# A change to a kernel

A Trainium2 kernel in raw Bass for eight cores. Each change is traced through the code before it is run; then its result is given, and at the end why.

## The inputs

From the reference program:

~~~python
D_MODEL = 1024
BATCH = 16
SEQ = 2048
DEPTH = 1
Q_BLOCK = 128
SB_HEADS = 16
SB_HEAD_DIM = 64
SB_WIDTH = SB_HEADS * SB_HEAD_DIM
CV_WIDTH = D_MODEL
CV_KERNEL = 31
LN_EPS = 1e-5
DEEPNORM_ALPHA = (2.0 * DEPTH) ** 0.25
DEEPNORM_BETA = (8.0 * DEPTH) ** -0.25
SPLIT_SIZES = (SB_WIDTH, SB_WIDTH, SB_WIDTH, SB_WIDTH, CV_WIDTH, CV_WIDTH, CV_WIDTH, D_MODEL, D_MODEL)
IN_WIDTH = sum(SPLIT_SIZES)
SPLIT_POINTS = tuple(int(i) for i in np.cumsum(SPLIT_SIZES)[:-1])
def setup_inputs(seed: int = 0) -> dict:
    key = jax.random.key(seed)
    ks = jax.random.split(key, 14)
    n = lambda kk, shape: jax.random.normal(kk, shape, dtype=jnp.float32)
    x = n(ks[0], (BATCH, SEQ, D_MODEL))
    ln_in_g = 1.0 + 0.02 * n(ks[1], (D_MODEL,))
    ln_in_b = 0.02 * n(ks[2], (D_MODEL,))
    w_in = n(ks[3], (DEPTH, D_MODEL, IN_WIDTH)) * D_MODEL ** -0.5
    w_sb_proj = n(ks[4], (DEPTH, SB_WIDTH, D_MODEL)) * (SB_WIDTH ** -0.5) * DEEPNORM_BETA
    conv_w = n(ks[5], (DEPTH, CV_KERNEL, CV_WIDTH)) * CV_KERNEL ** -0.5
    conv_b = 0.02 * n(ks[6], (DEPTH, CV_WIDTH))
    conv_ln_g = 1.0 + 0.02 * n(ks[7], (DEPTH, CV_WIDTH))
    conv_ln_b = 0.02 * n(ks[8], (DEPTH, CV_WIDTH))
    w_cv_proj = n(ks[9], (DEPTH, CV_WIDTH, D_MODEL)) * (CV_WIDTH ** -0.5) * DEEPNORM_BETA
    w_out = n(ks[10], (DEPTH, D_MODEL, D_MODEL)) * (D_MODEL ** -0.5) * DEEPNORM_BETA
    ln_post_g = 1.0 + 0.02 * n(ks[11], (DEPTH, D_MODEL))
    ln_post_b = 0.02 * n(ks[12], (DEPTH, D_MODEL))
    return {"x": x, "ln_in_g": ln_in_g, "ln_in_b": ln_in_b, "w_in": w_in,
            "w_sb_proj": w_sb_proj, "conv_w": conv_w, "conv_b": conv_b,
            "conv_ln_g": conv_ln_g, "conv_ln_b": conv_ln_b, "w_cv_proj": w_cv_proj,
            "w_out": w_out, "ln_post_g": ln_post_g, "ln_post_b": ln_post_b}
~~~

## The kernel

This version passes the check below. Parts that the changes do not touch are left out, as marked.

~~~python
import numpy as np
from contextlib import ExitStack
import concourse.bass as bass
import concourse.mybir as mybir
from concourse.bass_utils import run_bass_kernel_spmd
F32 = mybir.dt.float32
BF16 = mybir.dt.bfloat16
AF = mybir.ActivationFunctionType
ALU = mybir.AluOpType
S = 2048
D = 1024
NB = 16
NCH = 8
# ... lines 14 to 17 left out
def rev_free(ap):
    a = [list(d) for d in ap.ap]
    step, n = a[-1]
# ... lines 21 to 26 stand in the diff
LAG_T, LAG_PV = 4, 5
ITEMS = [(c, qb, hh) for c in range(NCH) for qb in range(NB) for hh in range(2)]
NI = len(ITEMS)
PROJ = [(gi, t4) for gi in range(3) for t4 in range(4)]
W_SEQ = 88
PAIRS = [(c, t4) for c in range(NCH) for t4 in range(4)]
# ... lines 33 to 46 left out
        for c, g4 in PAIRS:
            tiles.append(((s, "v", c, g4), "A" if (c + g4) % 2 == 0 else "D", c))
        for gi, t4 in PROJ:
# ... lines 50 to 54 left out
        for c, t4 in PAIRS:
            tiles.append(((s, "sg", c, t4), "A", 32 + 2 * c))
# ... lines 57 to 60 left out
                    tiles.append(((s, "uv", c + 1, t4), "D", 50 + 2 * c))
# ... lines 62 to 64 left out
                    tiles.append(((s, "cv", c, t4), "A", None))
        for c, t4 in PAIRS:
            tiles.append(((s, "zz", c, t4), "A", 64 + c))
        for c, t4 in PAIRS:
            tiles.append(((s, "pg", c, t4), "A", 72 + 2 * c))
            tiles.append(((s, "py", c, t4), "D", 73 + 2 * c))
        for tb in range(NB):
# ... lines 72 to 74 left out
ACC, OUT, EVA, EVD, W_LAST = {}, {}, {}, {}, {}
for key_, eng_, w_ in tile_plan():
    ACC[key_] = len(ACC) + 1
    OUT[key_] = eng_
    if eng_ == "A" or key_[1] == "z":
        EVA[key_] = len(EVA) + 1
    if eng_ == "D":
        EVD[key_] = len(EVD) + 1
    if w_ is not None:
        W_LAST[key_[0] * W_SEQ + w_] = ACC[key_]
EV = {"A": EVA, "D": EVD}
GRP_END, QK_END = [], []
# ... lines 87 to 94 stand in the diff
    ln_in_g = nc.dram_tensor("ln_in_g", [D], F32, kind="ExternalInput").ap()
    ln_in_b = nc.dram_tensor("ln_in_b", [D], F32, kind="ExternalInput").ap()
    w_in = nc.dram_tensor("w_in", [D, 9 * D], F32, kind="ExternalInput").ap()
# ... lines 98 to 101 left out
    cln_b = nc.dram_tensor("conv_ln_b", [D], F32, kind="ExternalInput").ap()
    w_cv = nc.dram_tensor("w_cv_proj", [D, D], F32, kind="ExternalInput").ap()
    w_out = nc.dram_tensor("w_out", [D, D], F32, kind="ExternalInput").ap()
# ... lines 105 to 110 stand in the diff
            return E(nc.sbuf_tensor(name, shape, dt))
# ... lines 112 to 122 stand in the diff
        ws = [sb("ws%d" % i, [128, NCH * 128], BF16) for i in range(NWS)]
        sg = [sb("sg%d" % i, [128, 512], F32) for i in range(2)]
        st6 = [sb("st6_%d" % i, [128, 12], F32) for i in range(10)]
# ... lines 126 to 132 stand in the diff
                return U[:, off // 2: off // 2 + nelem]
            return U[:, off // 2: off // 2 + 2 * nelem].bitcast(F32)
        lg = [E(nc.psum_tensor("lg%d" % i, [128, 1024], F32)) for i in range(2)]
        pt = [E(nc.psum_tensor("pt%d" % i, [128, 1024], BF16)) for i in range(2)]
        po = [E(nc.psum_tensor("po%d" % i, [128, 512], F32)) for i in range(2)]
        PP = [lg[0][:, 0:512], lg[0][:, 512:1024], lg[1][:, 0:512], lg[1][:, 512:1024],
              po[0][:, :], po[1][:, :]]
        hT3 = hT[:, :].rearrange("p (c t) -> p c t", c=NCH)
        vrev3 = R1[:, :].rearrange("p (b f) -> p b f", b=NB)
        m1T3 = R1[:, :].rearrange("p (c t) -> p c t", c=NCH)
# ... lines 143 to 154 stand in the diff
        g_in = uview(43008, 1024, F32)
        b_in = uview(47104, 1024, F32)
        qT = [uview(i * 4096, S, BF16) for i in range(2)]
        kT = [uview(8192 + i * 4096, S, BF16) for i in range(2)]
        szT = [uview(16384 + i * 4096, S, BF16) for i in range(2)]
# ... lines 160 to 173 stand in the diff
        fxt = [uview(49152 + i * 4096, 1024, F32) for i in range(FXT)]
        ft1 = [R1[:, i * 2048:(i + 1) * 2048].bitcast(F32) for i in range(8)] + \
              [R2[:, i * 2048:(i + 1) * 2048].bitcast(F32) for i in range(8)]
# ... lines 177 to 181 left out
        s_iota = sem("s_iota")
        s_const = sem("s_const")
        s_ident = sem("s_ident")
# ... lines 185 to 190 stand in the diff
        s_mv = sem("s_mv")
        s_sqrt = sem("s_sqrt")
# ... lines 193 to 198 left out
        s_ht = sem("s_ht")
        s_w = [sem("s_w%d" % i) for i in range(NWS)]
# ... lines 201 to 207 stand in the diff
        s_qk = sem("s_qk")
        s_sig = sem("s_sig")
# ... lines 210 to 212 left out
        s_wT = sem("s_wT")
        s_pv = sem("s_pv")
# ... lines 215 to 223 stand in the diff
        s_var = sem("s_var")
        s_vsq = sem("s_vsq")
        s_rs6 = sem("s_rs6")
        s_z0 = sem("s_z0")
        s_z1 = sem("s_z1")
# ... lines 229 to 235 stand in the diff
        s_fmv = sem("s_fmv")
        s_fsq = sem("s_fsq")
# ... lines 238 to 252 left out
        def barrier(e, k):
            e.drain().then_inc(s_bar, 1)
            e.wait_ge(s_bar, 5 * k)
# ... lines 256 to 275 left out
        def w_load(e, i):
            if i >= NWS:
                e.wait_ge(s_acc, W_LAST[i - NWS])
            e.dma_start(out=ws3[i % NWS], in_=w_spec(i).rearrange("(k p) n -> p k n", p=128)).then_inc(s_w[i % NWS], 16)
# ... lines 280 to 282 left out
        def sp_prog(e):
# ... lines 284 to 287 left out
            for s in range(NSEQ):
                bk = 1 + 8 * s
                e.dma_start(out=g_in, in_=ln_in_g.partition_broadcast(128)).then_inc(s_gb, 16)
                e.dma_start(out=b_in, in_=ln_in_b.partition_broadcast(128)).then_inc(s_gb, 16)
                for tb in range(NB):
                    g = s * NB + tb
                    if g >= NXT:
# ... lines 295 to 302 stand in the diff
                    if k < NB:
                        g = s * NB + k
# ... lines 305 to 308 left out
                    if 0 <= k - 14 < NB:
                        tb = k - 14
                        e.wait_ge(s_f2ab, s * NB + tb + 1)
                        e.dma_start(out=y_d[s, tb * 128:(tb + 1) * 128, :], in_=ft1[tb]).then_inc(s_y, 16)
                e.wait_ge(s_y, 16 * NB * (s + 1))
                barrier(e, bk + 8)
# ... lines 315 to 323 stand in the diff
                bk = 1 + 8 * s
                w0 = W_SEQ * s
                e.wait_ge(s_gb, 96 * s + 32)
                for tb in range(NB):
                    g = s * NB + tb
                    e.wait_ge(s_mg, g + 1)
                    if g >= NHB:
# ... lines 331 to 338 stand in the diff
                    w_load(e, w0 + i)
                barrier(e, bk + 2)
# ... lines 341 to 343 left out
                for n in range(NI):
# ... lines 345 to 354 left out
                    e.tensor_tensor(out=wb[g % NWB][:, 0:L], in0=PiX[g % NPIX][:, 0:L],
                                    in1=PiX[g % NPIX][:, 1:L + 1], op=ALU.subtract).then_inc(s_sub, 1)
                barrier(e, bk + 3)
                for i in range(16):
# ... lines 359 to 389 stand in the diff
                for j, (c, t4) in enumerate(PAIRS):
                    if t4 == 0:
# ... lines 392 to 401 stand in the diff
                e.wait_ge(s_gb, 96 * s + 96)
                for k in range(NB + 14):
                    if 0 <= k - 6 < NB:
                        tb = k - 6
                        e.wait_ge(s_fmg, s * NB + tb + 1)
                        e.tensor_tensor(out=ft1[tb], in0=ft1[tb], in1=fb_in, op=ALU.add).then_inc(s_fab, 1)
                    if 0 <= k - 13 < NB:
                        tb = k - 13
                        e.wait_ge(s_f2mg, s * NB + tb + 1)
                        e.tensor_tensor(out=ft1[tb], in0=ft1[tb], in1=fb_po, op=ALU.add).then_inc(s_f2ab, 1)
                barrier(e, bk + 8)
        def pe_gemm(e, key, acc, wt, rhs3, t4):
            for kc in range(NCH):
                ins = e.matmul(out=acc, lhsT=wt[:, kc, :], rhs=rhs3[:, kc, t4 * 512:(t4 + 1) * 512],
                               start=(kc == 0), stop=(kc == NCH - 1))
            ins.then_inc(s_acc, 1)
# ... lines 418 to 432 stand in the diff
            nqk = 0
            grp = [0, 0]
            for s in range(NSEQ):
                bk = 1 + 8 * s
                w0 = W_SEQ * s
                for tb in range(NB):
                    g = s * NB + tb
                    b = tb % 2
                    e.wait_ge(s_hb, g + 1)
                    if g >= 2:
# ... lines 443 to 449 stand in the diff
                    wt = w_wait(e, w0 + c)
                    acc = PP[j % 6]
                    if j >= 6:
                        bank_wait(e, (s, "v") + PAIRS[j - 6])
                    for j4 in range(4):
                        tb_ = g4 * 4 + j4
                        for kc in range(NCH):
                            ins = e.matmul(out=acc[:, j4 * 128:(j4 + 1) * 128], lhsT=hT3[:, kc, tb_ * 128:(tb_ + 1) * 128],
# ... lines 458 to 467 left out
                def pe_proj(c, gi, t4):
                    wt = w_wait(e, w0 + 8 + 3 * c + gi)
                    slot_wait()
# ... lines 471 to 477 stand in the diff
                    if n < NI:
# ... lines 479 to 506 left out
                    if 0 <= n - LAG_T < NI:
# ... lines 508 to 510 left out
                        for gr in range(groups_of(i)):
                            G = grp[0]
# ... lines 513 to 520 left out
                    if 0 <= n - LAG_PV < NI:
# ... lines 522 to 527 left out
                        for gr in range(groups_of(i)):
                            G = grp[1]
# ... lines 530 to 551 left out
                def bank(key):
                    if len(banks) >= 6:
                        bank_wait(e, banks[-6])
                    banks.append(key)
                    return PP[(len(banks) - 1) % 6]
                e.wait_ge(s_upad, 2 * s + 2)
                for c in range(-1, NCH):
                    if c + 1 < NCH:
                        wv_ = w_wait(e, w0 + 50 + 2 * c)
                        wg = w_wait(e, w0 + 51 + 2 * c)
                        for t4 in range(4):
# ... lines 563 to 597 stand in the diff
                        bank_wait(e, (s, "zz") + PAIRS[j - 4])
                    pe_gemm(e, (s, "zz", c, t4), PP[j % 4], wz, hT3, t4)
                barrier(e, bk + 6)
                for j, (c, t4) in enumerate(PAIRS):
                    wg = w_wait(e, w0 + 72 + 2 * c)
                    wy = w_wait(e, w0 + 73 + 2 * c)
# ... lines 604 to 620 left out
        def act_prog(e):
# ... lines 622 to 624 left out
            for s in range(NSEQ):
                bk = 1 + 8 * s
                e.wait_ge(s_const, 2)
                for k in range(NB + 8):
                    if 0 <= k - 2 < NB:
                        g = s * NB + k - 2
                        e.wait_ge(s_mv, g + 1)
                        e.activation(out=rstd[g % NST][:, :], in_=mv[g % NST][:, 1:2], func=AF.Sqrt,
                                     bias=epsb[:, :], scale=1.0).then_inc(s_sqrt, 1)
                    if 0 <= k - 4 < NB:
# ... lines 635 to 638 left out
                        e.activation(out=t1s[g % NT1], in_=xts[g % NXT], func=AF.Identity, bias=nmr[g % NST][:, :],
# ... lines 640 to 648 stand in the diff
                    if (c + g4) % 2 == 0:
                        e.wait_ge(s_acc, ACC[s, "v", c, g4])
                        e.activation(out=vrev3[:, g4 * 4:(g4 + 1) * 4, c * 128:(c + 1) * 128],
                                     in_=PP[j % 6].rearrange("p (j f) -> p j f", j=4), func=AF.Copy).then_inc(s_evA, 1)
                barrier(e, bk + 2)
# ... lines 654 to 705 left out
                for c in range(-1, NCH):
                    if c + 1 < NCH:
                        for t4 in range(4):
                            j = 4 * (c + 1) + t4
                            e.wait_ge(s_acc, ACC[s, "ug", c + 1, t4])
                            if j >= 2:
                                e.wait_ge(s_evD, EVD[(s, "uv") + PAIRS[j - 2]])
# ... lines 713 to 743 stand in the diff
                        e.activation(out=sg[i % 2][:, :], in_=PP[i % 4], func=AF.Silu).then_inc(s_evA, 1)
                barrier(e, bk + 6)
                for j, (c, t4) in enumerate(PAIRS):
                    e.wait_ge(s_acc, ACC[s, "pg", c, t4])
                    if j >= 2:
                        e.wait_ge(s_evD, EVD[(s, "py") + PAIRS[j - 2]])
                    e.activation(out=sg[j % 2][:, :], in_=PP[(2 * j) % 6], func=AF.Sigmoid).then_inc(s_evA, 1)
                barrier(e, bk + 7)
                for k in range(NB + 14):
# ... lines 753 to 762 left out
                    if 0 <= k - 9 < NB:
# ... lines 764 to 766 left out
                        e.activation(out=rstd[i][:, :], in_=mv[i][:, 1:2], func=AF.Sqrt,
                                     bias=epsb[:, :], scale=1.0).then_inc(s_f2sq, 1)
                    if 0 <= k - 11 < NB:
# ... lines 770 to 772 left out
                        e.activation(out=ft1[k - 11], in_=ft1[k - 11], func=AF.Identity, bias=nmr[i][:, :],
# ... lines 774 to 788 stand in the diff
                bk = 1 + 8 * s
                e.wait_ge(s_gb, 96 * s + 32)
                for k in range(NB + 5):
# ... lines 792 to 800 left out
                    if 0 <= k - 3 < NB:
# ... lines 802 to 804 left out
                        e.reciprocal(out=rstd[b][:, :], in_=rstd[b][:, :]).then_inc(s_rcp, 1)
                        e.wait_ge(s_rcp, g + 1)
                        e.scalar_tensor_tensor(out=nmr[b][:, :], in0=mv[b][:, 0:1], scalar=-1.0,
                                               in1=rstd[b][:, :], op0=ALU.mult, op1=ALU.mult).then_inc(s_nmr, 1)
                    if 0 <= k - 5 < NB:
                        g = s * NB + k - 5
# ... lines 811 to 819 stand in the diff
                        e.tensor_copy(out=vrev3[:, g4 * 4:(g4 + 1) * 4, c * 128:(c + 1) * 128],
                                      in_=PP[j % 6].rearrange("p (j f) -> p j f", j=4)).then_inc(s_evD, 1)
                barrier(e, bk + 2)
# ... lines 823 to 868 left out
                bi = 0
                for c in range(-1, NCH):
                    if c + 1 < NCH:
                        for t4 in range(4):
                            j = 4 * (c + 1) + t4
# ... lines 874 to 935 stand in the diff
                    if 0 <= k - 1 < NB:
# ... lines 937 to 992 left out
    return nc
# ... lines 994 to 1000 stand in the diff
        "ln_in_b": np.ascontiguousarray(inputs["ln_in_b"], dtype=np.float32),
        "w_in": np.ascontiguousarray(inputs["w_in"][0], dtype=np.float32),
# ... lines 1003 to 1014 left out
    for i in range(n):
        m = dict(common)
        m["x"] = np.ascontiguousarray(shards[i])
# ... lines 1018 to 1021 stand in the diff
~~~

## The check

Each version is built for the chip and then run in the instruction-level simulator with its race detector on. The run must end, and the outputs must be finite and agree with the reference within bounds. A version can fail by a data race, a semaphore race, a deadlock, NaN or inf, wrong values, a read of memory that it has not written, or a refusal by the build. The simulator fills memory that was never written with NaN and refuses most reads of bytes that still belong to an earlier tile.

## Change 1, to the kernel above

~~~diff
--- before.py
+++ after.py
@@ -21,6 +21,16 @@
     off = ap.offset + step * (n - 1)
     a[-1] = [-step, n]
     return bass.AP(tensor=ap.tensor, offset=off, ap=a)
+def free_ap(ap, off, dims):
+    return bass.AP(tensor=ap.tensor, offset=ap.offset + off, ap=[list(ap.ap[0])] + [list(d) for d in dims])
+NPH = 4
+NG = 32
+ND = 9
+NJ = 36
+NTAU = S // NPH
+LAG_W = 2
+NWC = 4
+LAG_P = 12
 NXT, NT1, NHB, NST = 5, 4, 3, 5
 FXT, FT1 = 6, 16
 NPIX, NWB, NWT = 5, 5, 4
@@ -87,8 +97,6 @@
 for n_ in range(NSEQ * NI):
     GRP_END.append((GRP_END[-1] if GRP_END else 0) + groups_of(n_ % NI))
     QK_END.append((QK_END[-1] if QK_END else 0) + pieces_of(n_ % NI))
-def sq_before(m, cc):
-    return 8 * m + cc - 6 if cc >= 6 else 8 * (m - 1) + cc + (6 if cc < 2 else 0)
 def build_program():
     nc = bass.Bass("TRN2", target_bir_lowering=False)
     x_d = nc.dram_tensor("x", [NSEQ, S, D], F32, kind="ExternalInput").ap()
@@ -105,6 +113,8 @@
     ln_post_g = nc.dram_tensor("ln_post_g", [D], F32, kind="ExternalInput").ap()
     ln_post_b = nc.dram_tensor("ln_post_b", [D], F32, kind="ExternalInput").ap()
     y_d = nc.dram_tensor("y", [NSEQ, S, D], F32, kind="ExternalOutput").ap()
+    u_d = nc.dram_tensor("u_phases", [NCH, 128, NPH, NTAU], BF16, kind="Internal").ap()
+    v_d = nc.dram_tensor("v_phases", [NCH, 128, NPH, NTAU], BF16, kind="Internal").ap()
     with ExitStack() as es:
         E = es.enter_context
         def sb(name, shape, dt):
@@ -112,11 +122,12 @@
         def sem(name):
             return E(nc.semaphore(name))
         identb = sb("identb", [128, 128], BF16)
-        Jb = sb("Jb", [128, 128], BF16)
-        ones32 = sb("ones32", [128, 128], F32)
+        negmask = sb("negmask", [128, 128], BF16)
+        bones = sb("bones", [128, 128], F32)
+        mask32 = sb("mask32", [128, 32], BF16)
         epsb = sb("epsb", [128, 1], F32)
-        cw = sb("cw", [128, NCH * 31], F32)
-        cvec = sb("cvec", [128, 3 * NCH], F32)
+        wP = sb("wP", [128, NG * NJ], BF16)
+        cvec = sb("cvec", [128, 3 * NG], F32)
         hT = sb("hT", [128, NCH * S], BF16)
         R1 = sb("R1", [128, NCH * S], BF16)
         R2 = sb("R2", [128, NCH * S], BF16)
@@ -126,7 +137,7 @@
         mv = [sb("mv%d" % i, [128, 2], F32) for i in range(10)]
         rstd = [sb("rstd%d" % i, [128, 1], F32) for i in range(10)]
         nmr = [sb("nmr%d" % i, [128, 1], F32) for i in range(10)]
-        UB = 96256
+        UB = 94288
         U = sb("U", [128, UB // 2], BF16)
         def uview(off, nelem, dt):
             if dt == BF16:
@@ -143,12 +154,13 @@
         gT3 = R2[:, :].rearrange("p (c t) -> p c t", c=NCH)
         pT3 = gT3
         ws3 = [w[:, :].rearrange("p (k n) -> p k n", k=NCH) for w in ws]
-        cw3 = cw[:, :].rearrange("p (c j) -> p c j", c=NCH)
-        io1 = uview(94800, 128, F32)
-        io2 = uview(94800 + 512, 128, F32)
+        wP3 = wP[:, :].rearrange("p (g j) -> p g j", g=NG)
+        io1 = uview(64000, 128, F32)
         cwrow = uview(55296, 1024, F32)
         cvrow = uview(59392, 1024, F32)
         ident32 = uview(63488, 128, F32)
+        cwrep = uview(0, NG * 128, F32)
+        cvrep = uview(16384, NG * 128, F32)
         xts = [uview(i * 4096, 1024, F32) for i in range(NXT)]
         t1s = [uview(20480 + i * 4096, 1024, F32) for i in range(NT1)]
         hbs = [uview(36864 + i * 2048, 1024, BF16) for i in range(NHB)]
@@ -160,14 +172,19 @@
         PiX = [uview(24576 + i * 8208, S + 1, F32) for i in range(NPIX)]
         wb = [uview(65616 + i * 4096, S, BF16) for i in range(NWB)]
         wT = [uview(86096 + i * 2048, 1024, BF16) for i in range(NWT)]
-        negmask = uview(94288, 128, BF16)
         czero = po[1][:, 0:1]
-        ucT3 = uview(0, NCH * S, F32).rearrange("p (c t) -> p c t", c=NCH)
-        uT = [uview(65536 + i * 4160, S + 32, BF16) for i in range(2)]
-        Dg3 = uview(73856, 31 * 128, BF16).rearrange("p (j n) -> p j n", j=31)
-        meanA = uview(65536, S, F32)
-        rstdA = uview(65536 + 8192, S, F32)
-        tmp6 = [uview(81920 + i * 2048, 512, F32) for i in range(6)]
+        ucP = [uview(i * 2048, NTAU, F32) for i in range(NG)]
+        uW = [uview(65536 + i * 4096, S, BF16) for i in range(2)]
+        uP = [uview(73728 + i * 4160, 4 * (NTAU + 8), BF16).rearrange("p (g t) -> p g t", g=4) for i in range(2)]
+        Wc = [uview(82048 + i * 2304, ND * 128, BF16) for i in range(NWC)]
+        ysum = R2[:, 2048:3072].bitcast(F32)
+        qsum = R2[:, 3072:4096].bitcast(F32)
+        sqt = [R2[:, i * 1024:(i + 1) * 1024].bitcast(F32) for i in range(2)]
+        meanP = uview(65536, NTAU, F32)
+        rstdP = uview(65536 + 2048, NTAU, F32)
+        tn = [uview(69632 + i * 2048, NTAU, F32) for i in range(6)]
+        vP = [uview(81920 + i * 1024, NTAU, BF16) for i in range(4)]
+        vN = [uview(86016 + i * 4096, S, BF16) for i in range(2)]
         mT3 = uview(0, NCH * S, BF16).rearrange("p (c t) -> p c t", c=NCH)
         tAB = [uview(85888, 512, F32), uview(87936, 512, F32)]
         wo = [uview(32768 + i * 8192, NCH * 512, BF16).rearrange("p (k n) -> p k n", k=NCH) for i in range(2)]
@@ -185,6 +202,8 @@
         s_cwld = sem("s_cwld")
         s_cvld = sem("s_cvld")
         s_cwps = sem("s_cwps")
+        s_rep = sem("s_rep")
+        s_bz = sem("s_bz")
         s_x = [sem("s_x%d" % i) for i in range(NXT)]
         s_gb = sem("s_gb")
         s_bns = sem("s_bns")
@@ -201,7 +220,6 @@
         s_acc = sem("s_acc")
         s_evA = sem("s_evA")
         s_evD = sem("s_evD")
-        s_io3 = sem("s_io3")
         s_mask = sem("s_mask")
         s_pix0 = sem("s_pix0")
         s_cz = sem("s_cz")
@@ -215,9 +233,13 @@
         s_gate = sem("s_gate")
         s_upad = sem("s_upad")
         s_dg = sem("s_dg")
-        s_sqA = sem("s_sqA")
-        s_sqD = sem("s_sqD")
-        s_sqP = sem("s_sqP")
+        s_uw = sem("s_uw")
+        s_ur = [sem("s_ur%d" % i) for i in range(2)]
+        s_zero = sem("s_zero")
+        s_ys = sem("s_ys")
+        s_qs = sem("s_qs")
+        s_vw = [sem("s_vw%d" % i) for i in range(4)]
+        s_vr = [sem("s_vr%d" % i) for i in range(2)]
         s_sum = sem("s_sum")
         s_mean = sem("s_mean")
         s_m2 = sem("s_m2")
@@ -229,7 +251,6 @@
         s_z2 = sem("s_z2")
         s_z5 = sem("s_z5")
         s_madd = sem("s_madd")
-        s_mT = sem("s_mT")
         s_wo = sem("s_wo")
         s_fx = [sem("s_fx%d" % i) for i in range(FXT)]
         s_fbn = sem("s_fbn")
@@ -295,8 +316,31 @@
                         e.wait_ge(s_t1, g - NXT + 1)
                         e.wait_ge(s_mv, g - NXT + 1)
                     e.dma_start(out=xts[g % NXT], in_=x_d[s, tb * 128:(tb + 1) * 128, :]).then_inc(s_x[g % NXT], 16)
-                for j in range(7):
+                for j in range(4):
                     barrier(e, bk + 1 + j)
+                for c in range(NCH):
+                    k = s * NCH + c
+                    e.wait_ge(s_evD, EVD[s, "uv", c, 3])
+                    e.dma_start(out=u_d[c], in_=uW[c % 2].rearrange("p (a t) -> p a t", a=NPH)).then_inc(s_uw, 16)
+                    e.wait_ge(s_uw, 16 * (k + 1))
+                    if c >= 2:
+                        e.wait_ge(s_acc, ACC[s, "cv", c - 2, 3])
+                    for g4 in range(4):
+                        e.dma_start(out=uP[c % 2][:, g4, 0:NTAU],
+                                    in_=u_d[c, g4 * 32:(g4 + 1) * 32].rearrange("c a t -> a c t")).then_inc(s_ur[c % 2], 16)
+                barrier(e, bk + 5)
+                for g in range(NG):
+                    c, g4 = g // 4, g % 4
+                    e.wait_ge(s_z2, s * NG + g + 1)
+                    e.dma_start(out=v_d[c, g4 * 32:(g4 + 1) * 32].rearrange("c a t -> a c t"), in_=vP[g % 4]).then_inc(s_vw[g % 4], 16)
+                    if g4 == 3:
+                        for j in range(4):
+                            e.wait_ge(s_vw[j], 16 * (s * NCH + c + 1))
+                        if c >= 2:
+                            e.wait_ge(s_z5, s * 32 + 4 * (c - 1))
+                        e.dma_start(out=vN[c % 2].rearrange("p (a t) -> p a t", a=NPH), in_=v_d[c]).then_inc(s_vr[c % 2], 16)
+                barrier(e, bk + 6)
+                barrier(e, bk + 7)
                 for v, t in ((ln_in_g, fg_in), (ln_in_b, fb_in), (ln_post_g, fg_po), (ln_post_b, fb_po)):
                     e.dma_start(out=t, in_=v.partition_broadcast(128)).then_inc(s_gb, 16)
                 for k in range(NB + 14):
@@ -315,9 +359,7 @@
         def pool_prog(e):
             e.iota(io1, pattern=[[1, 128]], base=0, channel_multiplier=-1,
                    allow_small_or_imprecise_dtypes=True).then_inc(s_iota, 1)
-            e.iota(io2, pattern=[[1, 128]], base=-127, channel_multiplier=1,
-                   allow_small_or_imprecise_dtypes=True).then_inc(s_iota, 1)
-            e.memset(ones32[:, :], 1.0).then_inc(s_const, 1)
+            e.memset(wP[:, :], 0.0).then_inc(s_const, 1)
             e.memset(epsb[:, :], EPS).then_inc(s_const, 1)
             barrier(e, 1)
             for s in range(NSEQ):
@@ -331,8 +373,6 @@
                         e.wait_ge(s_ltr, g - NHB + 1)
                     e.tensor_tensor(out=hbs[g % NHB], in0=t1s[g % NT1], in1=b_in, op=ALU.add).then_inc(s_hb, 1)
                 barrier(e, bk + 1)
-                e.iota(io1, pattern=[[1, 128]], base=0, channel_multiplier=-1,
-                       allow_small_or_imprecise_dtypes=True).then_inc(s_io3, 1)
                 for i in range(NPIX):
                     e.memset(PiX[i][:, 0:1], 1.0).then_inc(s_pix0, 1)
                 for i in range(NCH):
@@ -359,31 +399,35 @@
                     w_load(e, w0 + 32 + i)
                 barrier(e, bk + 4)
                 for i in range(2):
-                    e.memset(uT[i][:, S:S + 32], 0.0).then_inc(s_upad, 1)
-                for i in range(16):
+                    e.memset(uP[i][:, :, NTAU:NTAU + 8], 0.0).then_inc(s_upad, 1)
+                e.memset(ysum, 0.0).then_inc(s_zero, 1)
+                e.memset(qsum, 0.0).then_inc(s_zero, 1)
+                e.wait_ge(s_zero, 2 * s + 2)
+                for i in range(6):
                     w_load(e, w0 + 48 + i)
+                for g in range(NG):
+                    if g % 4 == 0:
+                        for i in range(6 + g // 2, min(16, 8 + g // 2)):
+                            w_load(e, w0 + 48 + i)
+                    k = s * NG + g
+                    e.wait_ge(s_evA, EVA[s, "cv", g // 4, g % 4])
+                    if k:
+                        e.wait_ge(s_ys, k)
+                    e.tensor_tensor(out=ysum, in0=ysum, in1=ucP[g], op=ALU.add).then_inc(s_ys, 1)
+                    if k:
+                        e.wait_ge(s_qs, k)
+                    e.tensor_tensor(out=qsum, in0=qsum, in1=sqt[g % 2], op=ALU.add).then_inc(s_qs, 1)
                 barrier(e, bk + 5)
-                for t4 in range(4):
-                    tsl = slice(t4 * 512, (t4 + 1) * 512)
-                    for cc in range(NCH):
-                        if cc % 3 == 1:
-                            if t4 > 0 or cc >= 6:
-                                e.wait_ge(s_sum, 2 * sq_before(4 * s + t4, cc) + 2)
-                            e.tensor_tensor(out=tmp6[cc % 6], in0=ucT3[:, cc, tsl], in1=ucT3[:, cc, tsl],
-                                            op=ALU.mult).then_inc(s_sqP, 1)
-                    e.wait_ge(s_mean, s * 4 + t4 + 1)
-                    e.tensor_tensor(out=rstdA[:, tsl], in0=meanA[:, tsl], in1=meanA[:, tsl],
-                                    op=ALU.mult).then_inc(s_m2, 1)
                 for i in range(4):
                     w_load(e, w0 + 64 + i)
-                for i in range(32):
-                    t4 = i % 4
-                    if i % 4 == 0 and i // 4 + 4 < 8:
-                        w_load(e, w0 + 64 + i // 4 + 4)
-                    e.wait_ge(s_z0, s * 32 + i + 1)
-                    e.wait_ge(s_rs6, 4 * (s + 1))
-                    e.tensor_tensor(out=tmp6[i % 6], in0=tmp6[i % 6], in1=rstdA[:, t4 * 512:(t4 + 1) * 512],
-                                    op=ALU.mult).then_inc(s_z1, 1)
+                e.wait_ge(s_mean, s + 1)
+                e.tensor_tensor(out=rstdP, in0=meanP, in1=meanP, op=ALU.mult).then_inc(s_m2, 1)
+                for g in range(NG):
+                    if g % 4 == 0 and g // 4 + 4 < 8:
+                        w_load(e, w0 + 64 + g // 4 + 4)
+                    e.wait_ge(s_z0, s * NG + g + 1)
+                    e.wait_ge(s_rs6, s + 1)
+                    e.tensor_tensor(out=tn[g % 6], in0=tn[g % 6], in1=rstdP, op=ALU.mult).then_inc(s_z1, 1)
                 barrier(e, bk + 6)
                 for i in range(4):
                     w_load(e, w0 + 72 + i)
@@ -392,10 +436,9 @@
                         for i in range(2 * c + 4, min(16, 2 * c + 6)):
                             w_load(e, w0 + 72 + i)
                     k = s * 32 + j
-                    a = tAB[j % 2]
                     e.wait_ge(s_evD, EVD[s, "py", c, t4])
-                    e.tensor_tensor(out=a, in0=a, in1=m1T3[:, c, t4 * 512:(t4 + 1) * 512],
-                                    op=ALU.add).then_inc(s_madd, 1)
+                    e.tensor_tensor(out=mT3[:, c, t4 * 512:(t4 + 1) * 512], in0=tAB[j % 2],
+                                    in1=m1T3[:, c, t4 * 512:(t4 + 1) * 512], op=ALU.add).then_inc(s_madd, 1)
                 barrier(e, bk + 7)
                 for i in range(2):
                     e.dma_start(out=wo[i], in_=w_out[:, i * 512:(i + 1) * 512].rearrange("(k p) n -> p k n", p=128)).then_inc(s_wo, 16)
@@ -418,15 +461,14 @@
         def bank_wait(e, key):
             e.wait_ge(rel[OUT[key]], EV[OUT[key]][key])
         def pe_prog(e):
-            e.wait_ge(s_cwld, 16)
-            e.wait_ge(s_ident, 3)
-            for cc in range(NCH):
-                ins = e.matmul(out=po[0][:, cc * 32: cc * 32 + 31], lhsT=cwrow[0:31, cc * 128:(cc + 1) * 128],
-                               rhs=ident32[0:31, 0:31], start=True, stop=True)
+            e.wait_ge(s_ident, 2)
+            e.wait_ge(s_rep, 2)
+            for g in range(NG):
+                ins = e.matmul(out=lg[0][:, g * 32: g * 32 + 31], lhsT=cwrep[0:31, g * 128:(g + 1) * 128],
+                               rhs=rev_free(ident32[0:31, 0:31]), start=True, stop=True)
             ins.then_inc(s_cwps, 1)
-            e.wait_ge(s_cvld, 48)
-            for cc in range(NCH):
-                ins = e.matmul(out=po[1][:, cc * 4: cc * 4 + 3], lhsT=cvrow[0:3, cc * 128:(cc + 1) * 128],
+            for g in range(NG):
+                ins = e.matmul(out=po[1][:, g * 4: g * 4 + 3], lhsT=cvrep[0:3, g * 128:(g + 1) * 128],
                                rhs=ident32[0:3, 0:3], start=True, stop=True)
             ins.then_inc(s_cwps, 1)
             barrier(e, 1)
@@ -443,7 +485,7 @@
                         e.wait_ge(s_ht, g - 1)
                     for fc in range(NCH):
                         ins = e.matmul(out=lg[b][:, fc * 128:(fc + 1) * 128], lhsT=hbs[g % NHB][:, fc * 128:(fc + 1) * 128],
-                                       rhs=Jb[:, :], start=True, stop=True)
+                                       rhs=identb[:, :], start=True, stop=True)
                     ins.then_inc(s_ltr, 1)
                 barrier(e, bk + 1)
                 for j, (c, g4) in enumerate(PAIRS):
@@ -471,7 +513,7 @@
                     key = (s, "qkz"[gi], c, t4)
                     pe_gemm(e, key, lg[len(slots) % 2][:, 0:512], wt, hT3, t4)
                     slots.append(("proj", key))
-                e.wait_ge(s_mask, s + 1)
+                e.wait_ge(s_mask, 1)
                 for gi, t4 in PROJ:
                     pe_proj(0, gi, t4)
                 for n in range(NI + LAG_PV):
@@ -563,35 +605,20 @@
                             pe_gemm(e, (s, "uv", c + 1, t4), bank((s, "uv", c + 1, t4)), wv_, hT3, t4)
                             pe_gemm(e, (s, "ug", c + 1, t4), bank((s, "ug", c + 1, t4)), wg, hT3, t4)
                     if c >= 0:
-                        e.wait_ge(s_dg, s * NCH + c + 1)
-                        for t4 in range(4):
-                            e.wait_ge(s_evD, EVD[s, "uv", c, min(3, t4 + 1)])
-                            acc = bank((s, "cv", c, t4))
-                            for j in range(31):
-                                o = t4 * 512 + 30 - j
-                                ins = e.matmul(out=acc, lhsT=Dg3[:, j, :], rhs=uT[c % 2][:, o:o + 512],
-                                               start=(j == 0), stop=(j == 30))
+                        e.wait_ge(s_ur[c % 2], 64 * (s * NCH // 2 + c // 2 + 1))
+                        for g4 in range(4):
+                            g = 4 * c + g4
+                            e.wait_ge(s_dg, s * NG + g + 1)
+                            acc = bank((s, "cv", c, g4))
+                            for d in range(ND):
+                                ins = e.matmul(out=acc, lhsT=Wc[g % NWC][:, d * 128:(d + 1) * 128],
+                                               rhs=uP[c % 2][:, g4, d:d + NTAU], start=(d == 0), stop=(d == ND - 1))
                             ins.then_inc(s_acc, 1)
                 barrier(e, bk + 5)
-                for t4 in range(4):
-                    tsl = slice(t4 * 512, (t4 + 1) * 512)
-                    s1, s2 = PP[(2 * t4) % 6], PP[(2 * t4 + 1) % 6]
-                    if t4 == 3:
-                        e.wait_ge(s_mean, s * 4 + 1)
-                        e.wait_ge(s_var, s * 4 + 1)
-                    for cc in range(NCH):
-                        e.matmul(out=s1, lhsT=ones32[:, :], rhs=ucT3[:, cc, tsl],
-                                 start=(cc == 0), stop=(cc == NCH - 1)).then_inc(s_sum, 1)
-                        m = 4 * s + t4
-                        if cc % 3 == 0:
-                            e.wait_ge(s_sqA, m * 3 + cc // 3 + 1)
-                        elif cc % 3 == 1:
-                            e.wait_ge(s_sqP, m * 3 + cc // 3 + 1)
-                        else:
-                            e.wait_ge(s_sqD, m * 2 + cc // 3 + 1)
-                        e.matmul(out=s2, lhsT=ones32[:, :], rhs=tmp6[cc % 6],
-                                 start=(cc == 0), stop=(cc == NCH - 1)).then_inc(s_sum, 1)
-                e.wait_ge(s_var, s * 4 + 4)
+                e.wait_ge(s_ys, NG * (s + 1))
+                e.matmul(out=PP[4], lhsT=bones[:, :], rhs=ysum, start=True, stop=True).then_inc(s_sum, 1)
+                e.wait_ge(s_qs, NG * (s + 1))
+                e.matmul(out=PP[5], lhsT=bones[:, :], rhs=qsum, start=True, stop=True).then_inc(s_sum, 1)
                 for j, (c, t4) in enumerate(PAIRS):
                     wz = w_wait(e, w0 + 64 + c)
                     if j >= 4:
@@ -640,9 +667,9 @@
                                      scale=rstd[g % NST][:, :]).then_inc(s_t1, 1)
                     if 0 <= k - 8 < NB:
                         g = s * NB + k - 8
-                        tr = NB - 1 - (k - 8)
+                        tb = k - 8
                         e.wait_ge(s_ltr, g + 1)
-                        e.activation(out=hT3[:, :, tr * 128:(tr + 1) * 128],
+                        e.activation(out=hT3[:, :, tb * 128:(tb + 1) * 128],
                                      in_=lg[(k - 8) % 2][:, :].rearrange("p (c t) -> p c t", c=NCH), func=AF.Copy).then_inc(s_ht, 1)
                 barrier(e, bk + 1)
                 for j, (c, g4) in enumerate(PAIRS):
@@ -713,31 +740,29 @@
                             e.activation(out=sg[j % 2][:, :], in_=PP[(bi + 1) % 6], func=AF.Sigmoid).then_inc(s_evA, 1)
                             bi += 2
                     if c >= 0:
-                        for t4 in range(4):
-                            e.wait_ge(s_acc, ACC[s, "cv", c, t4])
-                            e.activation(out=ucT3[:, c, t4 * 512:(t4 + 1) * 512], in_=PP[bi % 6], func=AF.Identity,
-                                         bias=cvec[:, c:c + 1], scale=1.0).then_inc(s_evA, 1)
+                        for g4 in range(4):
+                            g = 4 * c + g4
+                            e.wait_ge(s_acc, ACC[s, "cv", c, g4])
+                            e.activation(out=ucP[g], in_=PP[bi % 6], func=AF.Identity,
+                                         bias=cvec[:, g:g + 1], scale=1.0)
+                            if g >= 2:
+                                e.wait_ge(s_qs, s * NG + g - 1)
+                            e.activation(out=sqt[g % 2], in_=PP[bi % 6], func=AF.Square,
+                                         bias=cvec[:, g:g + 1], scale=1.0).then_inc(s_evA, 1)
                             bi += 1
                 barrier(e, bk + 5)
-                for t4 in range(4):
-                    tsl = slice(t4 * 512, (t4 + 1) * 512)
-                    for cc in range(0, NCH, 3):
-                        m = 4 * s + t4
-                        if t4 > 0 or cc >= 6:
-                            e.wait_ge(s_sum, 2 * sq_before(m, cc) + 2)
-                        e.activation(out=tmp6[cc % 6], in_=ucT3[:, cc, tsl], func=AF.Square).then_inc(s_sqA, 1)
-                    e.wait_ge(s_var, s * 4 + t4 + 1)
-                    e.activation(out=rstdA[:, tsl], in_=rstdA[:, tsl], func=AF.Sqrt, bias=epsb[:, :], scale=1.0).then_inc(s_vsq, 1)
-                for k in range(32 + 5):
-                    if 0 <= k - 2 < 32:
-                        i = k - 2
-                        c = i // 4
-                        e.wait_ge(s_z1, s * 32 + i + 1)
-                        e.activation(out=tmp6[i % 6], in_=tmp6[i % 6], func=AF.Silu,
-                                     bias=cvec[:, 2 * NCH + c:2 * NCH + c + 1],
-                                     scale=cvec[:, NCH + c:NCH + c + 1]).then_inc(s_z2, 1)
-                    if 0 <= k - 4 < 32:
-                        i = k - 4
+                e.wait_ge(s_var, s + 1)
+                e.activation(out=rstdP, in_=rstdP, func=AF.Sqrt, bias=epsb[:, :], scale=1.0).then_inc(s_vsq, 1)
+                for k in range(NG + LAG_P):
+                    if 0 <= k - LAG_W < NG:
+                        g = k - LAG_W
+                        e.wait_ge(s_z1, s * NG + g + 1)
+                        if g >= 4:
+                            e.wait_ge(s_vw[g % 4], 16 * (s * NCH + g // 4))
+                        e.activation(out=vP[g % 4], in_=tn[g % 6], func=AF.Silu, bias=cvec[:, 2 * NG + g:2 * NG + g + 1],
+                                     scale=cvec[:, NG + g:NG + g + 1]).then_inc(s_z2, 1)
+                    if 0 <= k - LAG_P + 1 < 32:
+                        i = k - LAG_P + 1
                         e.wait_ge(s_acc, ACC[(s, "zz") + PAIRS[i]])
                         if i >= 2:
                             e.wait_ge(s_z5, s * 32 + i - 1)
@@ -774,15 +799,35 @@
                                      scale=rstd[i][:, :]).then_inc(s_f2t, 1)
                 barrier(e, bk + 8)
         def dve_prog(e):
-            e.wait_ge(s_iota, 2)
+            e.memset(bones[:, :], 0.0).then_inc(s_bz, 1)
+            e.wait_ge(s_bz, 1)
+            for a in range(NPH):
+                e.memset(bones[32 * a:32 * (a + 1), 32 * a:32 * (a + 1)], 1.0 / D)
+            e.wait_ge(s_iota, 1)
             e.tensor_single_scalar(out=identb[:, :], in_=io1, scalar=0.0, op=ALU.is_equal).then_inc(s_ident, 1)
-            e.tensor_single_scalar(out=Jb[:, :], in_=io2, scalar=0.0, op=ALU.is_equal).then_inc(s_ident, 1)
             e.tensor_single_scalar(out=ident32, in_=io1, scalar=0.0, op=ALU.is_equal).then_inc(s_ident, 1)
+            e.tensor_scalar(out=negmask[:, :], in0=io1, scalar1=0.0, scalar2=-30000.0,
+                            op0=ALU.is_le, op1=ALU.mult).then_inc(s_mask, 1)
+            e.wait_ge(s_cwld, 16)
+            e.tensor_copy(out=cwrep[0:31, :].rearrange("p (g a c) -> p g a c", g=NG, a=NPH),
+                          in_=free_ap(cwrow[0:31, :], 0, [[32, NG], [0, NPH], [1, 32]])).then_inc(s_rep, 1)
+            e.wait_ge(s_cvld, 48)
+            e.tensor_copy(out=cvrep[0:3, :].rearrange("p (g a c) -> p g a c", g=NG, a=NPH),
+                          in_=free_ap(cvrow[0:3, :], 0, [[32, NG], [0, NPH], [1, 32]])).then_inc(s_rep, 1)
+            e.wait_ge(s_ident, 2)
+            for a in range(NPH):
+                ins = e.tensor_copy(out=mask32[32 * a:32 * (a + 1), :],
+                                    in_=ident32[32 * a:32 * (a + 1), 32 * a:32 * (a + 1)])
+            ins.then_inc(s_ident, 1)
+            e.wait_ge(s_const, 2)
             e.wait_ge(s_cwps, 1)
-            e.tensor_copy(out=cw3, in_=po[0][:, 0:256].rearrange("p (c j) -> p c j", c=NCH)[:, :, 0:31])
+            lg3 = lg[0][:, :].rearrange("p (g j) -> p g j", g=NG)
+            for a in range(NPH):
+                e.tensor_copy(out=wP3[32 * a:32 * (a + 1), :, NPH - 1 - a:NPH - 1 - a + 31],
+                              in_=lg3[32 * a:32 * (a + 1), :, 0:31])
             e.wait_ge(s_cwps, 2)
-            e.tensor_copy(out=cvec[:, :].rearrange("p (i c) -> p i c", i=3),
-                          in_=po[1][:, 0:32].rearrange("p (c i) -> p c i", c=NCH)[:, :, 0:3].rearrange("p c i -> p i c"))
+            e.tensor_copy(out=cvec[:, :].rearrange("p (i g) -> p i g", i=3),
+                          in_=po[1][:, 0:128].rearrange("p (g i) -> p g i", g=NG)[:, :, 0:3].rearrange("p g i -> p i g"))
             barrier(e, 1)
             grp = 0
             for s in range(NSEQ):
@@ -811,9 +856,6 @@
                         e.wait_ge(s_t1, g + 1)
                         e.tensor_tensor(out=t1s[g % NT1], in0=t1s[g % NT1], in1=g_in, op=ALU.mult).then_inc(s_mg, 1)
                 barrier(e, bk + 1)
-                e.wait_ge(s_io3, s + 1)
-                e.tensor_scalar(out=negmask, in0=io1, scalar1=0.0, scalar2=-30000.0,
-                                op0=ALU.is_le, op1=ALU.mult).then_inc(s_mask, 1)
                 for j, (c, g4) in enumerate(PAIRS):
                     if (c + g4) % 2 == 1:
                         e.wait_ge(s_acc, ACC[s, "v", c, g4])
@@ -874,62 +916,52 @@
                             e.wait_ge(s_acc, ACC[s, "uv", c + 1, t4])
                             e.wait_ge(s_evA, EVA[s, "ug", c + 1, t4])
                             if c >= 1:
-                                e.wait_ge(s_acc, ACC[s, "cv", c - 1, t4])
-                            e.tensor_tensor(out=uT[(c + 1) % 2][:, t4 * 512:(t4 + 1) * 512], in0=PP[bi % 6],
-                                            in1=sg[j % 2][:, :], op=ALU.mult).then_inc(s_evD, 1)
+                                e.wait_ge(s_uw, 16 * (s * NCH + c))
+                            e.tensor_tensor(out=free_ap(uW[(c + 1) % 2], t4 * 128, [[1, 128], [NTAU, NPH]]),
+                                            in0=PP[bi % 6].rearrange("p (t a) -> p t a", a=NPH),
+                                            in1=sg[j % 2][:, :].rearrange("p (t a) -> p t a", a=NPH),
+                                            op=ALU.mult).then_inc(s_evD, 1)
                             bi += 2
                     if c >= 0:
                         bi += 4
-                        if c >= 1:
-                            e.wait_ge(s_acc, ACC[s, "cv", c - 1, 3])
-                        ida = identb[:, :]
-                        cwa = cw3[:, c, :]
-                        e.tensor_tensor(out=Dg3,
-                                        in0=bass.AP(tensor=ida.tensor, offset=ida.offset, ap=[list(ida.ap[0]), [0, 31], list(ida.ap[1])]),
-                                        in1=bass.AP(tensor=cwa.tensor, offset=cwa.offset, ap=[list(cwa.ap[0]), list(cwa.ap[1]), [0, 128]]),
-                                        op=ALU.mult).then_inc(s_dg, 1)
+                    for g in range(4 * c + 4, 4 * c + 8):
+                        if 0 <= g < NG:
+                            if g >= NWC:
+                                e.wait_ge(s_acc, ACC[s, "cv", (g - NWC) // 4, (g - NWC) % 4])
+                            e.tensor_tensor(out=Wc[g % NWC].rearrange("p (d b n) -> p d b n", d=ND, b=NPH),
+                                            in0=free_ap(mask32[:, :], 0, [[0, ND], [0, NPH], [1, 32]]),
+                                            in1=free_ap(wP[:, :], g * NJ + NPH - 1, [[NPH, ND], [-1, NPH], [0, 32]]),
+                                            op=ALU.mult).then_inc(s_dg, 1)
                 barrier(e, bk + 5)
-                for t4 in range(4):
-                    tsl = slice(t4 * 512, (t4 + 1) * 512)
-                    m = 4 * s + t4
-                    for cc in (2, 5):
-                        if t4 > 0:
-                            e.wait_ge(s_sum, 2 * sq_before(m, cc) + 2)
-                        e.tensor_tensor(out=tmp6[cc % 6], in0=ucT3[:, cc, tsl], in1=ucT3[:, cc, tsl], op=ALU.mult).then_inc(s_sqD, 1)
-                    e.wait_ge(s_sum, 16 * m + 15)
-                    e.tensor_single_scalar(out=meanA[:, tsl], in_=PP[(2 * t4) % 6], scalar=1.0 / D, op=ALU.mult).then_inc(s_mean, 1)
-                    e.wait_ge(s_sum, 16 * m + 16)
-                    e.wait_ge(s_m2, m + 1)
-                    e.scalar_tensor_tensor(out=rstdA[:, tsl], in0=PP[(2 * t4 + 1) % 6], scalar=1.0 / D, in1=rstdA[:, tsl],
-                                           op0=ALU.mult, op1=ALU.subtract).then_inc(s_var, 1)
-                    e.wait_ge(s_vsq, m + 1)
-                    e.reciprocal(out=rstdA[:, tsl], in_=rstdA[:, tsl]).then_inc(s_rs6, 1)
-                for k in range(32 + 5):
-                    if k < 32:
-                        c, t4 = PAIRS[k]
+                e.wait_ge(s_sum, 2 * s + 1)
+                e.tensor_copy(out=meanP, in_=PP[4]).then_inc(s_mean, 1)
+                e.wait_ge(s_sum, 2 * s + 2)
+                e.wait_ge(s_m2, s + 1)
+                e.tensor_tensor(out=rstdP, in0=PP[5], in1=rstdP, op=ALU.subtract).then_inc(s_var, 1)
+                e.wait_ge(s_vsq, s + 1)
+                e.reciprocal(out=rstdP, in_=rstdP).then_inc(s_rs6, 1)
+                for k in range(NG + LAG_P):
+                    if k < NG:
                         if k >= 6:
-                            e.wait_ge(s_z5, s * 32 + k - 5)
-                        e.wait_ge(s_sum, 64 * (s + 1))
-                        e.wait_ge(s_mean, 4 * (s + 1))
-                        e.tensor_tensor(out=tmp6[k % 6], in0=ucT3[:, c, t4 * 512:(t4 + 1) * 512],
-                                        in1=meanA[:, t4 * 512:(t4 + 1) * 512], op=ALU.subtract).then_inc(s_z0, 1)
-                    if 0 <= k - 5 < 32:
-                        i = k - 5
+                            e.wait_ge(s_z2, s * NG + k - 5)
+                        e.wait_ge(s_mean, s + 1)
+                        e.tensor_tensor(out=tn[k % 6], in0=ucP[k], in1=meanP, op=ALU.subtract).then_inc(s_z0, 1)
+                    if 0 <= k - LAG_P < 32:
+                        i = k - LAG_P
                         c, t4 = PAIRS[i]
-                        e.wait_ge(s_z2, s * 32 + i + 1)
+                        e.wait_ge(s_vr[c % 2], 16 * (s * NCH // 2 + c // 2 + 1))
                         e.wait_ge(s_evA, EVA[s, "zz", c, t4])
-                        e.tensor_tensor(out=pT3[:, c, t4 * 512:(t4 + 1) * 512], in0=tmp6[i % 6], in1=sg[i % 2][:, :],
+                        e.tensor_tensor(out=pT3[:, c, t4 * 512:(t4 + 1) * 512].rearrange("p (t a) -> p t a", a=NPH),
+                                        in0=free_ap(vN[c % 2], t4 * 128, [[1, 128], [NTAU, NPH]]),
+                                        in1=sg[i % 2][:, :].rearrange("p (t a) -> p t a", a=NPH),
                                         op=ALU.mult).then_inc(s_z5, 1)
                 barrier(e, bk + 6)
                 for j, (c, t4) in enumerate(PAIRS):
                     e.wait_ge(s_acc, ACC[s, "py", c, t4])
                     e.wait_ge(s_evA, EVA[s, "pg", c, t4])
                     if j >= 2:
-                        e.wait_ge(s_mT, s * 32 + j - 1)
+                        e.wait_ge(s_madd, s * 32 + j - 1)
                     e.tensor_tensor(out=tAB[j % 2], in0=PP[(2 * j + 1) % 6], in1=sg[j % 2][:, :], op=ALU.mult).then_inc(s_evD, 1)
-                    lo = S - (t4 + 1) * 512
-                    e.wait_ge(s_madd, s * 32 + j + 1)
-                    e.tensor_copy(out=rev_free(mT3[:, c, lo:lo + 512]), in_=tAB[j % 2]).then_inc(s_mT, 1)
                 barrier(e, bk + 7)
                 e.wait_ge(s_gb, 96 * s + 96)
                 for k in range(NB + 14):
@@ -994,7 +1026,7 @@
 _CACHE = {}
 def kernel(**inputs):
     n = 8
-    x = np.ascontiguousarray(inputs["x"], dtype=np.float32)
+    x = np.ascontiguousarray(np.asarray(inputs["x"], dtype=np.float32)[:, ::-1, :])
     shards = x.reshape(n, NSEQ, S, D)
     common = {
         "ln_in_g": np.ascontiguousarray(inputs["ln_in_g"], dtype=np.float32),
@@ -1018,4 +1050,4 @@
         in_maps.append(m)
     res = run_bass_kernel_spmd(nc, in_maps, core_ids=list(range(n)))
     out = np.concatenate([np.asarray(r["y"]) for r in res.results], axis=0)
-    return out.reshape(16, S, D).astype(np.float32)
+    return np.ascontiguousarray(out.reshape(16, S, D)[:, ::-1, :]).astype(np.float32)
~~~

### Trace

1. The diff in order.
- Constants: `free_ap`, NPH=4, NG=32, ND=9, NJ=36, LAG_W=2, LAG_P=12; `sq_before` is removed.
- DRAM: `u_d`, `v_d`.
- SBUF: Jb, ones32 and cw go; negmask, bones, mask32 and wP come; cvec grows, UB shrinks, and U is laid out anew. ysum, qsum and sqt go into R2.
- Semaphores: s_rep, s_bz, s_uw, s_ur, s_zero, s_ys, s_qs, s_vw, s_vr replace s_sq*, s_io3 and s_mT.
- SP: the u round trip, the v round trip, split barriers.
- Pool: wP memset, uP padding, running sums, one normalising pass, `mT3` written directly.
- PE: setup matmuls, identb transposes, phase convolution, two sum matmuls.
- ACT: unreversed hT, Identity plus Square, silu into vP, zz at a longer lag.
- DVE: masks, replicas, wP, Wc, phase writes, z0 and pT.
- Host: x and y are reversed.

2. Space. Removed: 256+512+992+96 = 1856 B. Added: 256+512+64+2304+384 = 3520 B. UB falls by 1968 B, so the net change is −304 B. Inside U: uP ends at 82048, Wc at 82048+9216 = 91264, wT at 94288, vN at 94208, all within 94288. It fits.

3. Is the convolution right? `wP3[32a.., :, 3-a:...]` holds cw[30-j'] at index 3-a+j', through `rev_free(ident32...)`. Wc reads index 3+4d-b, so j' = 4d+a-b, the offset from output phase b to input phase a. The index runs from 0 (d=0, b=3) to 35 (d=8, b=0), within 36. Columns outside the 31 taps are zero: Pool's memset precedes, and DVE waits `s_const, 2`. uP is read up to 8+512 = 520, and its pad has been zeroed. The arithmetic agrees.

4. Time direction. Host reversal replaces Jb and `tr`; y stays reversed and the host undoes it. The visible lines are consistent.

5. u traffic. For c=1, DVE writes uW[0] (chunk 2) after `s_uw >= 16`, so DMA 0 has landed. SP reloads uP[c%2] after cv(c-2,3). s_ur counts 64 per chunk, and the next four DMAs on it start only after PE has passed the previous wait. No order is missing.

6. Running sums. ACT writes sqt[g%2] after `s_qs >= g-1`, which covers addition g-2. Both ACT reads of the bank precede the evA increment, and ucP is covered by the later instruction in ACT's strict FIFO. The additions wait on s_ys and s_qs for their own predecessors. bones yields a mean per phase over 1024 channels. This holds.

7. v traffic. vP[g%4] waits for `16*(s*NCH+g//4)`, the earlier DMA on that slot. vN reload at c waits for z5 4(c-1), the last reader of chunk c-2. At c=2 SP waits for pT 3. DVE does it at k=15 and needs zz 3 evacuated, at ACT k=14, where silu 12 needs from SP only the DMA of g=8, already issued. SP alone closes no cycle here.

8. Weights in the normalising phase. Pool first loads 64..67, then inside its g loop runs `if g % 4 == 0 and g // 4 + 4 < 8: w_load(e, w0 + 64 + g // 4 + 4)`, before that g's `s_z1` increment. `w_load` holds Pool on `s_acc >= W_LAST[i - NWS]`. Weight 64+c ends at tile zz(c,3), j = 4c+3. PE's zz j waits for the evacuation of j-4. ACT evacuates zz i at k = i+11, after silu g = k-2 = i+9 in the same trip; silu g needs `s_z1 >= g+1`. So evacuating zz i needs Pool to have passed g = i+9.

9. Does Pool ever wait for something that needs its own later trip? Waiting on weight 65 (zz j=7) needs the evacuation of zz 3, ACT k=14, silu 12, z1 = 13; even zz 0 needs silu 9 and z1 = 10. Pool reaches the wait on weight 65 at the load of 65+NWS, that is at g = 4(NWS-3).
- NWS=4: at g=4, z1 is 4. Stuck.
- NWS=5: at g=8, z1 is 8; ACT stops at k=10 on silu 8, before zz 0 (k=11). Stuck.
- NWS=6: at g=12, z1 is 12; ACT evacuates zz 0, 1 and 2 at k=11, 12 and 13, then stops at k=14 on silu 12. zz 3 is not evacuated, PE cannot issue j=7. Stuck.
- NWS=7 or more: weight 71 needs at most weight 64, whose tiles j=0..3 have no bank wait. Free.

10. Which NWS? Its line is left out, so it is bounded from printed ones. The old code evacuated zz i at k=i+4 after silu i+2: with NWS=4, Pool at i=4 needed zz 3, hence z1 6, with only 4 done. The passing kernel would have hung, so NWS is at least 5. For the upper bound: hT, R1 and R2 take 98304 B, U 94288, sg 4096, st6 480, mv, rstd and nmr 160, the constants 256+3520+4, together 201108 B without ws. Each ws is 2048 B. The Trainium skill puts usable SBUF at about 208 KiB per partition, leaving about 11700 B: five slots make 10240 B, six already exceed it by about 600 B. So NWS is 5; 6 gives the same outcome, and 7 would need 215444 B.

11. The cycle with NWS=5: Pool at g=8 waits for `s_acc` of zz(1,3); PE waits at zz j=4 for the evacuation of zz 0; ACT waits at k=10 for z1 9; only Pool gives z1 9. DVE waits for z2 and vr and feeds none of them. The earlier lag let ACT take zz 3 right after silu 5, which had z1 8 available.

12. Remaining places. The Wc wait on cv(g-4) follows PE order. In the u phase Pool's load at g=4m with NWS=5 waits on the weights of uv(m) or ug(m), issued before cv(m); no cycle. mT3 over ucP lies behind barriers. The DMAs whose sides split the partitions as `a c` match in element count; the builder's view of their shapes is not printed.

13. Forecast: data orders and arithmetic hold in the printed lines, but the lag of 12 puts the zz evacuations behind z1 increments that Pool withholds while waiting for those very tiles. The stop comes on every schedule, before any output is written. The only reservation is the hidden value of NWS, bounded by the space sum. A hang is expected.

Verdict before the run: it deadlocks (chance of passing: 8 in 100).

### Result

The version deadlocked.

~~~text
DeadlockException: Deadlock detected!
simulate(): machine quiescent with 5 timeline(s) still parked — deadlock:
  Core 0: PL waits for PE, PE waits for ACT, ACT waits for PL.
  Core 0: PL is stuck at I-37421 (EventSemaphore, just before kernel.py:300): s_acc (Sem130) is 292 and must be >= 296. PE I-11486 (Matmult, kernel.py:458) would add 1, but comes 8 instructions after I-11478, where PE is stuck; 539 more instructions would add to it.
  Core 0: PE is stuck at I-11478 (EventSemaphore, just before kernel.py:458): s_evA (Sem131) is 176 and must be >= 177. ACT I-28075 (Activation, kernel.py:769) would add 1, but comes 7 instructions after I-28068, where ACT is stuck; 303 more instructions would add to it.
  Core 0: ACT is stuck at I-28068 (EventSemaphore, just before kernel.py:762): s_z1 (Sem165) is 8 and must be >= 9. PL I-37425 (TensorTensor, kernel.py:430) would add 1, but comes 4 instructions after I-37421, where PL is stuck; 55 more instructions would add to it.
  Core 0: SP is stuck at I-39220 (EventSemaphore, just before kernel.py:335): s_z2 (Sem166) is 8 and must be >= 9. ACT I-28070 (Activation, kernel.py:762) would add 1, but comes 2 instructions after I-28068, where ACT is stuck; 55 more instructions would add to it.
  Core 0: DVE is stuck at I-33270 (EventSemaphore, just before kernel.py:954): s_evA (Sem131) is 176 and must be >= 177. ACT I-28075 (Activation, kernel.py:769) would add 1, but comes 7 instructions after I-28068, where ACT is stuck; 303 more instructions would add to it.
~~~

## Trying a fix

Steps 8 to 11 found this fault. PL's 296 is zz(1,3), required when loading weight 70; PE's 177 is zz 0's evacuation; ACT's 9 is z1 of g=8. The repair can delay Pool's loads past the z1 increments they need; LAG_P can stay 12.

~~~diff
--- before.py
+++ after.py
@@ -424,6 +424,6 @@
                 e.tensor_tensor(out=rstdP, in0=meanP, in1=meanP, op=ALU.mult).then_inc(s_m2, 1)
                 for g in range(NG):
-                    if g % 4 == 0 and g // 4 + 4 < 8:
-                        w_load(e, w0 + 64 + g // 4 + 4)
+                    if g % 4 == 0 and 0 <= g // 4 - 2 < 4:
+                        w_load(e, w0 + 64 + g // 4 + 2)
                     e.wait_ge(s_z0, s * NG + g + 1)
                     e.wait_ge(s_rs6, s + 1)
~~~

Weights 68 to 71 now load at g=8, 12, 16 and 20. With five slots, weight 70 waits for zz 7, which needs 13 z1 increments against 16 done; weight 71 waits for zz 11, needing 17 against 20. Load order and space stay unchanged. Weight 68 comes later but before zz 16 can need its evacuation. The remaining risk is a race or wrong value in the v round trip or a later phase, hidden until now. Chance of passing: 86 in 100.

The patched version passed the check.

The run confirms that the later loads remove the deadlock, in the simulator only; the patched version was not run on a chip. It cures the fault, adds no wait and keeps `LAG_P`. It gives up some prefetch: weights 68 and 69 could safely stay at g=0 and g=4. The forecast's "before zz 16 can need its evacuation" misnames the wait: zz 16 needs weight 68 itself and the evacuation of zz 12.

## Why change 1 failed

A load that reuses a slot must stand in Pool's stream after every increment of Pool's own that the slot's release depends on. The rule comes from the code: each engine's stream runs in order and a wait holds what follows it. The old lag protected these loads, since zz i was evacuated right after silu i+2. The waits are the program's own semaphores, so a chip would hang likewise (not run).

The trace in hindsight. The forecast was right. Steps 8 to 11 decided it, with five slots. NWS is on a line left out; step 10 bounded it from the old kernel's lags and a space sum, a sound inference. Its sum recounts: 201108 B, about 11700 B left, five slots 10240 B, six about 600 B over. The result settles that doubt, and the patched version settles for the simulator the doubts closed in steps 3 to 7 and the DMA shapes left open in step 12. Two details are false, though neither changes a conclusion. Step 11 has DVE waiting for z2 and vr; the message shows it parked on `s_evA`, for the evacuation that it needs for pT 0. Step 12 names the weights of uv(m) or ug(m); with five slots the loads at g=4m are 54+2m and 55+2m and wait for weights 49+2m and 50+2m, which are ug(m) and uv(m+1). PE issues both before cv(m), so there is still no cycle.

To carry over. When a pipeline lag between two uses on one engine is lengthened, recheck every slot-reuse wait on the engines that feed it: count how many items the feeder must deliver before the release that it awaits, and whether its own wait comes earlier.
